# A change to a kernel

A Trainium2 kernel in raw Bass. Each change is traced through the code before it is run; then its result is given, and at the end why.

## The inputs

From the reference program:

~~~python
D_MODEL = 1024
BATCH = 1
SEQ = 512
DEPTH = 2
A_HEADS = 8
A_HEAD_DIM = 64
IDX_HEADS = 8
IDX_DIM = 64
TOPK_MAX = 256
B_HEADS = 8
Q_RANK = 256
KV_RANK = 128
NOPE_DIM = 64
ROPE_DIM = 32
V_DIM = 64
ROPE_THETA = 10000.0
NUM_BUCKETS = 32
MAX_DISTANCE = 128
D_FF = 2816
CONV_WIDTH = 3
Q_BLOCK = 128
LN_EPS = 1e-5
RMS_EPS = 1e-6
DEEPNORM_ALPHA = (2 * DEPTH) ** 0.25
DEEPNORM_BETA = (8 * DEPTH) ** -0.25
A_WIDTH = A_HEADS * A_HEAD_DIM
B_WIDTH = B_HEADS * V_DIM
SPLIT_SIZES = (A_WIDTH, A_WIDTH, A_WIDTH, IDX_HEADS * IDX_DIM, IDX_DIM, IDX_HEADS,
               Q_RANK, KV_RANK, ROPE_DIM, D_MODEL, D_MODEL)
IN_WIDTH = sum(SPLIT_SIZES)
CHUNK = 64
N_A_LAYERS = DEPTH // 2
N_B_LAYERS = DEPTH - N_A_LAYERS
RET_HEADS = 8
RET_QK_DIM = D_MODEL // RET_HEADS
RET_V_DIM = 2 * RET_QK_DIM
RET_QK_WIDTH = RET_HEADS * RET_QK_DIM
RET_WIDTH = RET_HEADS * RET_V_DIM
RET_IN_WIDTH = 2 * RET_QK_WIDTH + 2 * RET_WIDTH
DIFF_HEADS = 8
DIFF_V_DIM = 2 * DIFF_HEAD_DIM
EPS = 1e-6
def setup_inputs(seed=0):
    out = dict(first_inputs(seed))
    for name, value in second_inputs(seed + 1).items():
        if name != "x":
            out[name + "_2"] = value
    return out
def setup_inputs(seed=0):
    import zlib
    import numpy as np
    out = dict(_drawn_inputs(seed))
    spreads = {}
    factors = {'rel_bias': 8.0,
     'b_ada': 4.835,
     'q_norm_g': 8.0,
     'kv_norm_g': 8.0,
     'conv_b': 8.0,
     'kv_norm_2': 3.154,
     'lam_q2_2': 25.488,
     'lam_k2_2': 200.0,
     'sub_norm_b_2': 119.314,
     'lam_k1_2': 4.104}
    for name, (base, spread) in spreads.items():
        noise = np.random.default_rng([zlib.crc32(name.encode()), seed]).standard_normal(out[name].shape)
        drawn = base * np.exp(spread * noise) if base else spread * noise
        out[name] = jnp.asarray(drawn.astype(out[name].dtype))
    for name, factor in factors.items():
        out[name] = (out[name] * factor).astype(out[name].dtype)
    return out
~~~

## The kernel

This version passes the check below. Parts that the changes do not touch are left out, as marked.

~~~python
import math
from contextlib import ExitStack
import numpy as np
import concourse.bass as bass
from concourse import mybir
fp32 = mybir.dt.float32
fp32r = mybir.dt.float32r
bf16 = mybir.dt.bfloat16
i32 = mybir.dt.int32
ALU = mybir.AluOpType
ACT = mybir.ActivationFunctionType
P = 128
D = 1024
S = 512
DEPTH = 2
# ... lines 16 to 25 left out
ALPHA = (2 * DEPTH) ** 0.25
# ... lines 27 to 44 left out
C_ID, C_ONE, C_MEAN, C_TRI, C_INV, C_SGN, C_LNE, C_RMSE, C_SEL, C_HALF, C_HOT, C_THR, NC = (
# ... lines 46 to 83 left out
def build(nc, a):
    ctx = ExitStack()
    with ctx:
# ... lines 87 to 89 left out
        def sem(name):
            return ctx.enter_context(nc.semaphore(name))
# ... lines 92 to 107 left out
        par = [keep(f"par{i}", NP1) for i in range(DEPTH)]
        assert at - par_at >= 4 * S
        par2 = keep("par2", NP2)
        mod = [keep(f"mod{i}", 48) for i in range(DEPTH)]
# ... lines 112 to 123 left out
        ident, ones, mean_w = ck[:, C_ID:C_ID + P], ck[:, C_ONE:C_ONE + P], ck[:, C_MEAN:C_MEAN + P]
# ... lines 125 to 159 left out
        ht = [sb(f"ht{i}", [P, S], (187 + 2 * i) * KB) for i in range(2)]
# ... lines 161 to 198 left out
        on = [sb(f"on{i}", [P, 256], 90 * KB + 1024 * i) for i in range(2)]
# ... lines 200 to 223 left out
        banks = [ctx.enter_context(nc.psum_tensor(f"bank{i}", [P, 512], fp32)) for i in range(8)]
# ... lines 225 to 231 left out
        tile_evac = sem("tile_evac")
# ... lines 233 to 295 left out
        rest_done = sem("rest_done")
        rest_ready = sem("rest_ready")
# ... lines 298 to 318 left out
        dec_loaded = sem("dec_loaded")
        tab_loaded = sem("tab_loaded")
        sw_done = sem("sw_done")
        qk_ready = sem("qk_ready")
        rot = sem("rot")
        rs_done = sem("rs_done")
        wt_ready = sem("wt_ready")
        ro_done = sem("ro_done")
        r_var = sem("r_var")
        r_std = sem("r_std")
        r_inv = sem("r_inv")
        on_ready = sem("on_ready")
        rt_done = sem("rt_done")
        ry_mul = sem("ry_mul")
        ry_hi = sem("ry_hi")
        ry_lo = sem("ry_lo")
        lam_ready = sem("lam_ready")
        lam_exp = sem("lam_exp")
        wd_ready = sem("wd_ready")
        o_sq = sem("o_sq")
        o_norm = sem("o_norm")
        g2_tanh = sem("g2_tanh")
        ms_done = sem("ms_done")
        ms_ready = sem("ms_ready")
        ms_inv = sem("ms_inv")
# ... lines 344 to 349 stand in the diff
        xt_copied = sem("xt_copied")
        gain_loaded = sem("gain_loaded")
        fac_ready = sem("fac_ready")
        pool_c = sem("pool_chain")
        y_squared = sem("y_squared")
        yg_ready = sem("yg_ready")
        y_summed = sem("y_summed")
        y_scaled = sem("y_scaled")
        y_out = sem("y_out")
        stored = sem("stored")
        bias_dram = nc.dram_tensor("bias_scratch", [S // 4, H, 4, S], fp32, kind="Internal").ap()
        TILE_PRE = 4
        def tdone(l, t):
            return TILE_PRE + l * TILES + t + 1
        def slot_no(l, m):
            return l * SLOTS + m
        def hidx(l, which):
            return 2 * l + which
        units = [(i, h) for i in range(NB) for h in range(H)]
        NU = len(units)
        def aidx(l, kind):
            return 2 * l + 1 - kind
        def beside(counts, steps):
            plan = []
            for c in counts:
# ... lines 375 to 389 left out
        OUT_FIRST = (7, 4)
# ... lines 391 to 395 left out
        BIAS_BANKS = (2, 3, 6, 7)
# ... lines 397 to 399 left out
        def _(sp):
# ... lines 401 to 413 left out
            def weights_loop(l, m, count, src, at):
                with sp.Fori(0, count // 2) as it:
# ... lines 416 to 424 left out
            for i in range(DEPTH):
# ... lines 426 to 434 left out
            for l in range(DEPTH):
                ws = a["w_stream"][l]
                k = 24 * l + 8
                for m in range(SLOT_IDX, SLOT_QK + 1):
                    if l or m >= 2:
                        weights(l, m, a["w_ukv"][l] if m == SLOT_UKV else ws[m - (m > SLOT_UKV)])
                    for _ in range((0, 2, 0, 1, 2, 1, 1, 1, 1, 1, 0)[m]):
# ... lines 442 to 470 left out
                    sp.dma_start(bias_in[u % 4][:, 0:n], bias_dram[32 * i:32 * i + 32, h, :, 0:n]
                                 ).then_inc(bias_full[u % 4], 16)
                    if u in (4, 9, 17, 25):
                        m = SLOT_GB + 2 + (4, 9, 17, 25).index(u)
                        weights(l, m, ws[m - 1])
                for m in range(SLOT_BR + 2, SLOT_UP):
                    weights(l, m, ws[m - 1])
                    if m in (SLOT_BR + 2, SLOT_OUT, SLOT_OUT + 2):
                        if m == SLOT_BR + 2:
                            sp.wait_ge(tile_done, tdone(l, TILE_GB + 7))
                        k = 24 * l + 18 + m - SLOT_BR - 2
                        ada(k, ada_last)
                        ada(k + 1, ada_last)
                weights_loop(l, SLOT_UP, SLOT_DOWN - SLOT_UP, ws, SLOT_UP - 1)
                for f in range(KD + 1):
                    if f < KD:
                        for s in range(2):
                            weights(l, SLOT_DOWN + 2 * f + s, a["w_down"][l, 2 * f + s])
                    if l == 0 and f < 4:
                        if f == 0:
                            sp.wait_ge(tile_done, tdone(0, TILE_DOWN - 1))
                        for k in range(24 + 2 * f, 26 + 2 * f):
                            ada(k, ada_late)
            ws = a["w_stream2"]
            tab = a["consts2"]
            weights(2, 0, ws[0])
            weights(2, 1, ws[1])
            sp.wait_ge(std_done, 2 * DEPTH)
            sp.dma_start(rope[:, :], tab[:, D_RC:D_DC]).then_inc(tab_loaded, 16)
            sp.dma_start(mean_w, tab[:, D_SW1:D_SW2]).then_inc(tab_loaded, 16)
            weights(2, 2, ws[2])
            weights(2, 3, ws[3])
            sp.wait_ge(h_ready, KD * (hidx(2, 0) + 1))
            for h in range(2):
                sp.dma_start(decay_first[h][:, :], tab[:, D_DEC + h * S:D_DEC + (h + 1) * S]).then_inc(dec0_loaded, 16)
            weights_loop(2, 4, SLOT2_OUTA - 2, ws, 4)
            sp.wait_ge(tile_done, tdone(2, TILE2_OUTA - 1))
            sp.dma_start(decay[:, :, :], tab[:, D_DEC + 2 * S:ND].rearrange("p (h s) -> p h s", h=H - 2)
                         ).then_inc(dec_loaded, 16)
            sp.wait_ge(gate_scaled, 16)
            sp.dma_start(rope[:, :], tab[:, D_DC:D_SW1]).then_inc(tab_loaded, 16)
            sp.dma_start(mean_w, tab[:, D_SW2:D_BLK]).then_inc(tab_loaded, 16)
            sp.dma_start(causal, tab[:, D_BLK:D_DEC]).then_inc(tab_loaded, 16)
            weights_loop(2, SLOT2_OUTA + 2, SLOTS2 - SLOT2_OUTA - 2, ws, SLOT2_OUTA + 2)
            sp.wait_ge(h_ready, KD * (hidx(2, 2) + 1))
            sp.dma_start(gain_row[:, :], a["gain"]).then_inc(gain_loaded, 16)
            for g in range(2 * NB):
                at = slice(512 * (g % 2), 512 * (g % 2) + 512)
                sp.wait_ge(y_out, g + 1)
                sp.dma_start(a["out"][g // 2][:, at], xt[:, g // 2, at]).then_inc(stored, 16)
            sp.wait_ge(stored, 16 * 2 * NB)
        @block.gpsimd
        def _(pool):
            def lo_parts(r, cols):
                for at in range(0, cols, 512):
                    part = slice(at, min(at + 512, cols))
                    ins = nc.gpsimd.tensor_tensor(w_lo[r][:, part], w_raw[r][:, part], w_hi[r][:, part].bitcast(fp32),
                                                  ALU.subtract)
# ... lines 529 to 532 left out
            def lo_loop(first, count, cols):
                with pool.Fori(0, count // 2) as it:
# ... lines 535 to 537 left out
            def norm_sub(l, which):
                k = 2 * l + which
                pool.wait_ge(rest_ready, k + 1)
                pool.wait_ge(var_ready, k + 1)
                for f in range(3, KD):
                    if f == KD - 1:
                        pool.wait_ge(sq_used, KD * (k + 1))
                    nc.gpsimd.tensor_tensor(x[:, f, :], x[:, f, :], ht[0][:, :], ALU.subtract).then_inc(zs_ready, 1)
# ... lines 546 to 551 left out
            for l in range(DEPTH):
# ... lines 553 to 579 left out
            for U in range(NB * H):
# ... lines 581 to 583 left out
                nc.gpsimd.tensor_tensor(y_lo[at], yt[U % 2][:, :, :], y_hi[at].bitcast(fp32), ALU.subtract).then_inc(ry_lo, 1)
# ... lines 585 to 595 left out
            def chain(ins):
                nonlocal n_pool
                n_pool += 1
                ins.then_inc(pool_c, 1)
                pool.wait_ge(pool_c, n_pool)
# ... lines 601 to 607 left out
            def out_lo(i, c):
                at = (slice(None), slice(4 * c, 4 * c + 4), slice(i * P, (i + 1) * P))
                pool.wait_ge(ry_hi, NB * H + 2 * i + c + 1)
                nc.gpsimd.tensor_tensor(yo_lo[at], yd[c][:, :].rearrange("p (j q) -> p j q", j=4),
                                        yo_hi[at].bitcast(fp32), ALU.subtract).then_inc(ry_lo, 1)
            def out_weights(s):
                n = slot_no(2, SLOT2_OUTB + s)
                pool.wait_ge(w_hi_done, n + 1)
                for at in range(0, SLOT, 512):
                    part = slice(at, at + 512)
                    ins = nc.gpsimd.tensor_tensor(wo[2 * s - 3][:, part], w_raw[n % 2][:, part],
                                                  wo[2 * s - 4][:, part].bitcast(fp32), ALU.subtract)
# ... lines 620 to 641 left out
        def _(pe):
# ... lines 643 to 646 left out
            def mm3(out, w, cols, xh, xl, first, last):
                nc.tensor.matmul(out, w[0][:, cols], xh, start=first, stop=False)
                nc.tensor.matmul(out, w[0][:, cols], xl, start=False, stop=False)
                return nc.tensor.matmul(out, w[1][:, cols], xh, start=False, stop=last)
            def split(l, m):
                r = slot_no(l, m) % 2
                return w_hi[r], w_lo[r]
            def tile(out, w, at, xh, xl, ks, k0=0, first=True, last=True):
                for k in range(ks):
                    ins = mm3(out, w, slice(at + k * P, at + (k + 1) * P), xh[:, k0 + k, :], xl[:, k0 + k, :],
                              first and k == 0, last and k == ks - 1)
                return ins
            def tiles_loop(l, m, t, slots, after_slot=None):
                n = slot_no(l, m)
                with pe.Fori(0, slots // 2) as it:
                    for s in range(2):
                        pe.wait_ge(w_ready, it * 2 + (n + s + 1))
                        for q in range(2):
                            tt = t + 2 * s + q
                            pe.wait_ge(tile_evac, it * 4 + tdone(l, tt - 4))
                            tile(banks[tt % 4][:, :], split(l, m + s), q * D, h_hi, h_lo, KD).then_inc(tile_done, 1)
                        if after_slot:
                            after_slot(it, s)
            def ada_columns_at(first, count):
                for j in range(first, first + count):
# ... lines 672 to 677 stand in the diff
                for j in range(4 * halves):
                    ins = nc.tensor.matmul(banks[bank][:, j:j + 1],
                                           ada_acc[late][:, part + j // 4, (j % 4) * P:(j % 4 + 1) * P],
                                           ones[:, 0:1], start=True, stop=True)
                ins.then_inc(ada_sum, 1)
            pe.sem_inc(tile_done, TILE_PRE)
            pe.wait_ge(loaded, LOADS)
            pe.wait_ge(wb_ready, 1)
            def bias_unit(i, G):
                n = (i + 1) * P
                bank = banks[BIAS_BANKS[G % 4]]
                if G >= 4:
                    pe.wait_ge(bias_out, G - 3)
                pe.wait_ge(step_act, G + 1)
                pe.wait_ge(step_dve, G + 1)
                for part in range(3):
                    for g in range(4):
                        ins = nc.tensor.matmul(bank[32 * g:32 * g + 32, 0:n], wb[part][:, min(g, 1), :],
                                               step[G % 4][:, g, 0:n], start=(part == 0), stop=(part == 2))
                ins.then_inc(bias_mm, 1)
            def ada_slot(k):
                half, s = divmod(k, 2)
                pe.wait_ge(ada_first[k], 16)
                if s == 0 and half >= 2:
# ... lines 702 to 724 left out
            def attention(l, kind):
# ... lines 726 to 733 left out
                for t in range(NU + 6):
# ... lines 735 to 748 left out
                    if 2 <= t <= NU + 1:
# ... lines 750 to 758 left out
                        for b in range(i + 1):
                            ins = nc.tensor.transpose(banks[6 + u % 2][:, b * P:(b + 1) * P],
                                                      L[u % 3][:, b * P:(b + 1) * P], ident)
# ... lines 762 to 773 left out
                    if kind == 0 and t >= 5 and (t - 5) % H == H - 1:
# ... lines 775 to 778 left out
                        for j in range(4):
                            ins = nc.tensor.transpose(banks[2][:, j * P:(j + 1) * P], O[i % 2][:, j * P:(j + 1) * P],
                                                      ident)
# ... lines 782 to 785 left out
                        if k == 0:
                            wait_slot(l, m)
                            wait_bank(l, BESIDE_TILE[kind] + tt, 1 + kind)
                        ins = mm3(banks[2 + tt % 2 if kind else 3][:, :], split(l, m), cols, h_hi[:, k, :], h_lo[:, k, :],
                                  k == 0, k == KD - 1)
                        if k == KD - 1:
                            ins.then_inc(tile_done, 1)
            def stat(w, bank, src, f, first=0):
                return nc.tensor.matmul(banks[bank][:, :], w, src, start=(f == first), stop=(f == KD - 1))
            def by_token(bank, src):
                for b in range(NB):
                    ins = nc.tensor.matmul(banks[bank][:, b:b + 1], src[:, b * P:(b + 1) * P], mean_w[:, 0:1],
                                           start=True, stop=True)
                return ins
            def norm_early(l, which):
                k = 2 * l + which
                pe.wait_ge(zcsum_ready, k + 1)
                nc.tensor.matmul(banks[5][:, :], mean_w, ln_shift[:, :], start=True, stop=False)
                by_token(4, ln_shift)
                pe.wait_ge(sq_used, KD * k + 7)
                by_token(3, ln_mean).then_inc(early_done, 1)
            def norm_stats(l, which, f):
                k = 2 * l + which
                t = TILE_DOWN if which else TILE_OUT
                if f == 4:
# ... lines 811 to 826 stand in the diff
                    wait_bank(l, t + q)
                    tile(banks[(t + q) % 4][:, :], split(l, m), q * D, h_hi, h_lo, KD).then_inc(tile_done, 1)
            def first_slot(l, m, t, xh, xl, high, n_high, low, n_low, nbanks=4):
                w = split(l, m)
                wait_slot(l, m)
                for q in range(2):
                    wait_bank(l, t + q, nbanks)
                for k in range(KD + 1):
                    if k < KD:
                        pe.wait_ge(high, n_high + k + 1)
                        for q in range(2):
                            cols = slice(q * D + k * P, q * D + (k + 1) * P)
                            for part in range(2):
                                nc.tensor.matmul(banks[q][:, :], w[part][:, cols], xh[:, k, :],
                                                 start=(k == 0 and part == 0), stop=False)
                    if k:
                        pe.wait_ge(low, n_low + k)
                        for q in range(2):
                            ins = nc.tensor.matmul(banks[q][:, :], w[0][:, q * D + (k - 1) * P:q * D + k * P],
                                                   xl[:, k - 1, :], start=False, stop=(k == KD))
                            if k == KD:
                                ins.then_inc(tile_done, 1)
            for l in range(DEPTH):
                first_slot(l, SLOT_IDX, TILE_IDX, h_hi, h_lo, h_hid, KD * hidx(l, 0), h_ready, KD * hidx(l, 0))
                for m in range(1, 4):
# ... lines 852 to 854 left out
                    if m == 2:
                        pe.wait_ge(kr_ready, l + 1)
                        for b in range(NB):
                            ins = nc.tensor.transpose(banks[4][:, b * H:(b + 1) * H], iw_row[:, b * P:(b + 1) * P],
                                                      ident[0:H, 0:H])
# ... lines 860 to 863 left out
                def c_squares(j):
# ... lines 865 to 868 left out
                    nc.tensor.matmul(banks[2][:, :], ones, c_sq[j][:, :], start=(j != 1), stop=(j != 0)
# ... lines 870 to 922 left out
                for half in range(2):
                    w = split(l, SLOT_VA + half)
                    wait_slot(l, SLOT_VA + half)
                    if half:
                        pe.wait_ge(o_evac, NU * (A + 1))
                        pe.wait_ge(tile_evac, tdone(l, TILE_VA - 1))
                        for i in range(NB):
                            for j in range(4):
                                ins = nc.tensor.transpose(banks[i][:, j * P:(j + 1) * P], OM[i][:, j * P:(j + 1) * P], ident)
# ... lines 932 to 980 left out
                def down(f):
                    for s in range(2):
# ... lines 983 to 987 left out
                        elif f == 7:
# ... lines 989 to 1041 left out
            def mean_squares(bank, src):
                for b in range(NB):
                    ins = nc.tensor.matmul(banks[bank][:, b:b + 1], src[:, b * P:(b + 1) * P], ones[:, 0:1], start=True,
                                           stop=True)
                ins.then_inc(ms_done, 1)
            def token_rows(number):
                pe.wait_ge(ms_inv, number)
                for b in range(NB):
                    ins = nc.tensor.matmul(banks[6][:, b * P:(b + 1) * P], ln_tok[:, 12 + b:13 + b].broadcast_to([P, P]), ident,
                                           start=True, stop=True)
                ins.then_inc(ms_rep, 1)
            swap_loop(2, SLOT2_Q, TILE2_Q, 8, qk[:, :, :, :].rearrange("p h w s -> p (h w) s"), 0, mean_w, 0, 2)
            values_loop(SLOT2_V, TILE2_V, 4)
            pe.wait_ge(sq_used, KD * (2 * DEPTH + 1))
# ... lines 1056 to 1079 left out
            def ret_transpose(U):
# ... lines 1081 to 1083 left out
                for j in range(2):
                    ins = nc.tensor.transpose(banks[2 + U % 2][:, j * P:(j + 1) * P],
                                              on[U % 2][:, j * P:(j + 1) * P], ident)
# ... lines 1087 to 1098 left out
            for h in range(H):
                for i in range(NB):
                    ret_values(h, i)
                    if NB * h + i >= 2:
                        ret_transpose(NB * h + i - 2)
                    if i == 1 and h + 1 < H:
                        ret_scores(h + 1)
                    if h >= 2 and i % 2:
                        out_part(0, (2 * (h - 2) + i // 2,))
            pe.wait_ge(wt_ready, NB * H)
            out_part(1, range(0, 2))
            ret_transpose(NB * H - 2)
            out_part(1, range(2, 4))
            ret_transpose(NB * H - 1)
            out_part(0, range(12, 16))
            out_part(1, range(4, 16))
            def out_a(f, it=0):
                pe.wait_ge(w_ready, it * 2 + (slot_no(2, SLOT2_OUTA + f) + 1))
                pe.wait_ge(tile_evac, it * 2 + tdone(2, TILE2_OUTA + f - 2))
                tile(banks[f % 2][:, :], split(2, SLOT2_OUTA + f % 2), 0, y_hi, y_lo, 16).then_inc(tile_done, 1)
            e0 = KD * (2 * DEPTH + 1)
            with pe.Fori(0, 3) as it:
                for q in range(2):
                    out_a(2 + q, it)
            pe.wait_ge(sq_used, e0 + KD)
# ... lines 1124 to 1130 stand in the diff
                    w = split(2, SLOT2_V2 + 2 * g + half)
                    wait_slot(2, SLOT2_V2 + 2 * g + half)
                    for b in range(NB):
                        if half == 0:
                            wait_bank(2, TILE2_V2 + 4 * g + b)
                        for k in range(4):
                            kk = 4 * half + k
                            ins = mm3(banks[b][:, :], (h_hi[:, kk, b * P:(b + 1) * P], h_lo[:, kk, b * P:(b + 1) * P]),
                                      slice(0, P), w[0][:, k * 512:(k + 1) * 512], w[1][:, k * 512:(k + 1) * 512],
                                      kk == 0, kk == KD - 1)
                        if half:
                            ins.then_inc(tile_done, 1)
                        elif b == NB - 1:
                            ins.then_inc(half_done, 1)
                        if b % 2:
                            f = 4 * g + 2 * half + b // 2
                            if f == 0:
                                pe.wait_ge(qk_ready, 2 + 24)
                                pe.wait_ge(x_ready, KD * 2 * DEPTH + 3)
                                pe.wait_ge(x_pool, KD - 3)
                            if f >= 2:
                                pe.wait_ge(xt_copied, f - 1)
                            for c in range(NB):
                                ins = nc.tensor.transpose(banks[4 + f % 2][:, c * P:(c + 1) * P], x[:, f, c * P:(c + 1) * P],
                                                          ident)
                            ins.then_inc(xt_done, 1)
                    if g == 0 and half == 0:
                        pe.wait_ge(sq_used, KD * (2 * DEPTH + 3))
# ... lines 1159 to 1161 left out
            swap_loop(2, SLOT2_Q2, TILE2_Q2, 4, q2, 24, mean_w, 2, 5)
# ... lines 1163 to 1174 left out
            UB = 2 * DEPTH * NU
# ... lines 1176 to 1195 left out
            def out_turn(i, c):
                bank = 7 if i == NB - 1 and c else 2
# ... lines 1198 to 1200 left out
                if bank == 2 and i + c:
                    pe.wait_ge(ry_mul, NB * H + 2 * i + c)
                for j in range(4):
                    ins = nc.tensor.transpose(banks[bank][:, j * P:(j + 1) * P],
                                              O2[i % 2][:, (4 * c + j) * P:(4 * c + j + 1) * P], ident)
# ... lines 1206 to 1208 left out
            for t in range(NU + 3):
# ... lines 1210 to 1218 left out
                if 2 <= t <= NU + 1:
# ... lines 1220 to 1224 left out
                    for b in range(i + 1):
                        ins = nc.tensor.transpose(banks[6 + u % 2][:, b * P:(b + 1) * P],
                                                  PD[u % 2][:, b * P:(b + 1) * P], ident)
# ... lines 1228 to 1243 left out
                for _ in range(1 if 20 <= t < 28 else 2 if t in (NU, NU + 1) else 0):
# ... lines 1245 to 1252 left out
        def _(act):
# ... lines 1254 to 1256 left out
            def chain(ins):
                nonlocal n_act
                n_act += 1
                ins.then_inc(act_c, 1)
                act.wait_ge(act_c, n_act)
            def split_hi(l, m, cols=SLOT):
                n = slot_no(l, m)
                act.wait_ge(w_full[n % 2], 16 * (n // 2 + 1))
                A_(w_hi[n % 2][:, 0:cols], w_raw[n % 2][:, 0:cols], ACT.Copy).then_inc(w_hi_done, 1)
            def split_hi_loop(it, l, m):
                n = slot_no(l, m)
                act.wait_ge(w_full[n % 2], it * 16 + 16 * (n // 2 + 1))
                A_(w_hi[n % 2][:, :], w_raw[n % 2][:, :], ACT.Copy).then_inc(w_hi_done, 1)
# ... lines 1270 to 1292 left out
            for i, G in BIAS_UNITS:
# ... lines 1294 to 1296 left out
                if G in (10, 18, 23, 28):
                    half = (10, 18, 23, 28).index(G)
                    act.wait_ge(ada_row, half + 1)
                    A_(ada_rows[half][:, :], banks[4 + half % 2][:, :], ACT.Copy).then_inc(ada_copied, 1)
# ... lines 1301 to 1307 left out
            def evac(l, t, out, nb=4, **how):
                act.wait_ge(tile_done, tdone(l, t))
                return A_(out, banks[t % nb][:, :], how.pop("func", ACT.Copy), **how)
            def outputs(kind, Ai, i, bank):
                act.wait_ge(yt_done, Ai * NB + i + 1)
                out = (yb_hi if kind else qa)[:, :, i * P:(i + 1) * P]
                A_(out, bank[:, :].rearrange("p (j q) -> p j q", j=4), ACT.Copy).then_inc(yt_hi, 1)
            def softmax(l, kind):
# ... lines 1316 to 1318 left out
                for t in range(NU + 8):
                    tt = ended(kind, t - 1)
                    if tt is not None:
                        act.wait_ge(tile_done, tdone(l, BESIDE_TILE[kind] + tt))
                        if kind:
                            out, scale = (qa[:, tt, :], HD ** -0.5) if tt < 4 else (ka[:, tt - 4, :], 1.0)
                            A_(out, banks[2 + tt % 2][:, :], ACT.Copy, scale=scale).then_inc(tile_evac, 1)
                        else:
                            A_(gates_b[:, tt, :], banks[3][:, :], ACT.Copy).then_inc(tile_evac, 1)
# ... lines 1328 to 1333 left out
                    if 2 <= t <= NU + 1:
                        u = t - 2
                        U = Ai * NU + u
                        n = (units[u][0] + 1) * P
                        act.wait_ge(t_done, U + 1)
                        if U >= 2:
                            act.wait_ge(pv_done, U - 1)
                        A_(PT[u % 2][:, 0:n], banks[6 + u % 2][:, 0:n], ACT.Copy).then_inc(pt_evac, 1)
                    if tt is not None and tt % 2:
                        split_hi(l, (SLOT_QK if kind else SLOT_GB) + tt // 2 + 2)
                    if kind == 0 and t >= 6 and (t - 6) % H == H - 1:
                        outputs(kind, Ai, (t - 6) // H, banks[2])
            def norm_tile(l, which, t, f, split_after=None):
                k = 2 * l + which
                if f == 0:
                    A_(ln_tok[:, 12:13], ln_eps, ACT.Sqrt)
                if split_after and f < 7:
                    act.wait_ge(tile_done, tdone(l, t + f))
                    split_hi(l, *split_after)
                for j in ((), (), (), (), (0, 1), (2, 3), (4, 5, 6), (7,))[f]:
                    if j < 4:
                        act.wait_ge(zc_ready, 4 * k + j + 1)
                    else:
                        act.wait_ge(tile_evac, tdone(l, t + j))
                    if k * KD + j >= 2:
                        act.wait_ge(sq_used, k * KD + j - 1)
# ... lines 1360 to 1369 stand in the diff
                    act.wait_ge(zn_ready, k * KD + j + 1)
                    A_(h_hi[:, j, :], banks[2 + j % 2][:, :], ACT.Identity, bias=ln_gb[:, 8 + j:9 + j]).then_inc(h_hid, 1)
                act.wait_ge(h_hid, KD * (k + 2))
            def x_shift(k, chunks):
                for f in chunks:
                    act.wait_ge(x_turned, KD * k + f + 1)
                    A_(x[:, f, :], x[:, f, :], ACT.Identity, bias=ln_ab[:, 8 + f:9 + f]).then_inc(x_ready, 1)
            for l in range(DEPTH):
                if l == 0:
                    for j in range(2, KD):
                        make_h(j)
                        if j == 3:
                            split_hi(0, 1)
                for t in range(8):
                    if t < 4:
                        evac(l, t, iq[:, t, :]).then_inc(tile_evac, 1)
                    elif t == 4:
                        act.wait_ge(tile_done, tdone(l, t))
                        A_(ik2[0:64, :], banks[0][0:64, :], ACT.Copy)
                        act.wait_ge(kr_ready, l + 1)
                        A_(ik2[64:128, :], banks[0][0:64, :], ACT.Copy).then_inc(tile_evac, 1)
                    else:
                        evac(l, t, c_raw[:, t - 5, :]).then_inc(tile_evac, 1)
                    if t % 2:
                        split_hi(l, SLOT_IDX + t // 2 + 2)
# ... lines 1395 to 1403 left out
                for u in range(len(PAIRS) + 1):
# ... lines 1405 to 1422 left out
                    if u == 7:
                        for j in range(3):
                            act.wait_ge(c_norm, 3 * l + j + 1)
                            A_(c_hi[:, j, :], c_raw[:, j, :], ACT.Copy).then_inc(c_hid, 1)
# ... lines 1427 to 1430 left out
                for pos, (what, j) in enumerate(UPS):
                    b = banks[pos % 4]
                    act.wait_ge(tile_done, tdone(l, TILE_UQ + pos))
                    if what == "q":
                        act.wait_ge(q_rope, H * l + j + 1)
                        A_(qm[0:64, j, :], b[0:64, :], ACT.Copy).then_inc(tile_evac, 1)
                        if j == H - 1:
                            split_hi(l, SLOT_UQ + 2)
                    else:
                        if j == 0:
                            act.wait_ge(ada_used, 2 * (12 * l + 9))
                        A_(km[0:64, 2 * j, :], b[0:64, :], ACT.Copy)
                        A_(km[0:64, 2 * j + 1, :], b[64:128, :], ACT.Copy).then_inc(tile_evac, 1)
# ... lines 1444 to 1450 left out
                for m in range(NB):
                    act.wait_ge(tile_done, tdone(l, TILE_VA + m))
                    A_(va[:, m, :], banks[4 + m][:, :], ACT.Copy).then_inc(tile_evac, 1)
# ... lines 1454 to 1457 left out
                for f in range(KD):
                    A_(gates_b[:, f, :], gates_b[:, f, :], ACT.Sigmoid).then_inc(sig_ready, 1)
                    if f < 4:
                        A_(h_hi[:, f, :], qa[:, f, :], ACT.Copy).then_inc(ys_hi, 1)
# ... lines 1462 to 1464 left out
                for f in range(KD + 1):
# ... lines 1466 to 1468 left out
                    if f < KD:
                        act.wait_ge(br_sum, l * KD + f + 1)
                        A_(m_hi[:, f, :], banks[f % 4][:, :], ACT.Copy).then_inc(br_hi, 1)
                        if l == 0:
                            A_(x[:, f, :], x[:, f, :], ACT.Copy, scale=ALPHA).then_inc(x_alpha, 1)
# ... lines 1474 to 1477 left out
                with act.Fori(0, KF // 2) as it:
                    for s in range(2):
# ... lines 1480 to 1494 left out
                        A_(u_hi[:, bass.ds(it * 2 + s, 1), :].rearrange("p o s -> p (o s)"), banks[4 + s][:, :], ACT.Copy
# ... lines 1496 to 1504 left out
            def take_h(chunks):
                for j in chunks:
                    act.wait_ge(h_tmp, j + 1)
                    A_(h_hi[:, j, :], ht[j % 2][:, :], ACT.Copy).then_inc(h_hid, 1)
            def raw_loop(m, t, slots, dst):
                with act.Fori(0, slots // 2) as it:
                    for q in range(4):
                        act.wait_ge(tile_done, it * 4 + tdone(2, t + q))
                        A_(dst[:, bass.ds(it * 4 + q, 1), :].rearrange("p o s -> p (o s)"), banks[q][:, :], ACT.Copy
# ... lines 1514 to 1525 left out
            for g in range(4):
                act.wait_ge(half_done, DEPTH * HALVES + g + 1)
                split_hi(2, SLOT2_V + 2 * g + 2)
                for f in range(4 * g, 4 * g + 4) if g < 2 else ():
                    x_shift(3, (f,))
                    act.wait_ge(x_ready, KD * 3 + f + 1)
                    act.wait_ge(sq_used, KD * 2 * DEPTH + f - 1)
# ... lines 1533 to 1538 left out
            def ret_hi(U):
                h, i = divmod(U, NB)
                act.wait_ge(ry_mul, U + 1)
                A_(y_hi[:, 2 * h:2 * h + 2, i * P:(i + 1) * P], yt[U % 2][:, :, :], ACT.Copy).then_inc(ry_hi, 1)
# ... lines 1543 to 1556 left out
            k0 = KD * (2 * DEPTH + 1)
            for f in range(KD):
                act.wait_ge(tile_done, tdone(2, TILE2_OUTA + f))
                act.wait_ge(sq_used, k0 + f - 1)
                bank = banks[OUT_FIRST[f] if f < 2 else f % 2]
                A_(sqp[f % 2][:, :], bank[:, :], ACT.Square, scale=1.0 / 32).then_inc(sq_ready, 1)
                A_(y2[:, f, :], bank[:, :], ACT.Copy).then_inc(tile_evac, 1)
                split_hi(2, SLOT2_OUTA + f + 2)
            for f in range(KD):
                if f < 3:
                    act.wait_ge(x_ready, KD * 2 * DEPTH + f + 1)
# ... lines 1568 to 1573 left out
                A_(h_hi[:, f, :], banks[2 + f % 2][:, :], ACT.Copy).then_inc(h_hid, 1)
            raw_loop(SLOT2_K2, TILE2_K2, 4, k2)
            for f in range(KD):
                act.wait_ge(sq_used, KD * (2 * DEPTH + 2) + f - 1)
                A_(sq[f % 2][:, :], x[:, f, :], ACT.Square, scale=1.0 / 32).then_inc(sq_ready, 1)
            def xt_copy(f):
                act.wait_ge(xt_done, f + 1)
                A_(xt[:, :, f * P:(f + 1) * P], banks[4 + f % 2][:, :].rearrange("p (b q) -> p b q", b=NB), ACT.Copy
                   ).then_inc(xt_copied, 1)
            for g in range(2):
                xt_copy(4 * g)
                xt_copy(4 * g + 1)
                act.wait_ge(half_done, DEPTH * HALVES + 4 + g + 1)
# ... lines 1587 to 1601 left out
            UB = 2 * DEPTH * NU
# ... lines 1603 to 1608 left out
            def out_hi(i, c):
                act.wait_ge(ry_mul, NB * H + 2 * i + c + 1)
                A_(yo_hi[:, 4 * c:4 * c + 4, i * P:(i + 1) * P],
                   yd[c][:, :].rearrange("p (j q) -> p j q", j=4), ACT.Copy).then_inc(ry_hi, 1)
            for t in range(NU + 4):
# ... lines 1614 to 1626 left out
                if 2 <= t <= NU + 1:
# ... lines 1628 to 1632 left out
                    A_(PT2[u % 2][:, 0:n], banks[6 + u % 2][:, 0:n], ACT.Copy).then_inc(pt_evac, 1)
# ... lines 1634 to 1645 left out
                if t in (18, 22):
# ... lines 1647 to 1649 left out
                    A_(wo[0 if t == 18 else 2][:, :], w_raw[n % 2][:, :], ACT.Copy).then_inc(w_hi_done, 1)
# ... lines 1651 to 1659 left out
        def _(dve):
# ... lines 1661 to 1664 left out
            def chain(ins):
                nonlocal n_dve
                n_dve += 1
                ins.then_inc(dve_c, 1)
                dve.wait_ge(dve_c, n_dve)
# ... lines 1670 to 1675 left out
            chain(V.tensor_scalar(qpos[:, :], qpos[:, :], selc[:, C_THR - C_SEL:C_THR - C_SEL + 1], None, ALU.subtract))
            V.tensor_scalar(qhalf[:, :], qpos[:, :], 0.5, None, ALU.add).then_inc(q_ready, 1)
            chain(V.tensor_tensor(relr[:, :], relb[:, 0:8], relb[:, 8:16], ALU.subtract))
            for part in range(3):
# ... lines 1680 to 1686 left out
                if part < 2:
                    chain(V.tensor_tensor(relr[:, :], relr[:, :], relf[:, :], ALU.subtract))
# ... lines 1689 to 1697 left out
            def ada_halves(number, count, late, part, bank):
                acc = banks[bank][:, :]
                with dve.Fori(0, count) as it:
# ... lines 1701 to 1750 left out
            def angles():
                chain(V.tensor_scalar(ang[0][r, :], posf[r, :], ck[r, C_INV:C_INV + 1], None, ALU.mult))
                chain(V.tensor_scalar(ang[1][r, :], ang[0][r, :], 1.0 / (2.0 * math.pi), magic, ALU.mult, ALU.add))
                chain(V.tensor_scalar(ang[1][r, :], ang[1][r, :], magic, None, ALU.subtract))
# ... lines 1755 to 1761 left out
            def first_lo(j):
# ... lines 1763 to 1768 left out
                V.tensor_tensor(h_lo[:, j, :], banks[4 + j % 2][:, :], f32(h_hi[:, j, :]), ALU.subtract).then_inc(h_ready, 1)
# ... lines 1770 to 1812 left out
            def outputs(l, i):
                dve.wait_ge(yt_hi, aidx(l, 1) * NB + i + 1)
                at = (slice(None), slice(0, 4), slice(i * P, (i + 1) * P))
                V.tensor_tensor(yb_lo[at], banks[i][:, :].rearrange("p (j q) -> p j q", j=4), f32(yb_hi[at]), ALU.subtract
# ... lines 1817 to 1830 left out
            def topk_step(i, step):
# ... lines 1832 to 1835 left out
                elif step < TOPK // 8:
# ... lines 1837 to 1840 left out
            def residual(l, which, t, f):
# ... lines 1842 to 1852 left out
                elif f < 4:
# ... lines 1854 to 1865 left out
                    ins = V.tensor_tensor(out, x[:, f, :], x[:, f - 1, :] if f in (1, 5) else total, ALU.add)
                    if f in (3, 6):
                        ins.then_inc(zsum_ready if f == 3 else zcsum_ready, 1)
                    else:
                        chain(ins)
                for j in {4: (1,), 5: (2, 3), 6: (4, 5, 6)}.get(f, ()):
                    dve.wait_ge(sq_ready, KD * k + j + 1)
                    if j > 1:
                        dve.wait_ge(sq_used, KD * k + j)
                    V.tensor_tensor(banks[7][:, :] if j < 6 else ln_mean[:, :], ln_sq[j % 2][:, :], banks[7][:, :], ALU.add
                                    ).then_inc(sq_used, 2 if j == 1 else 1)
            def affine(l, which):
                k = 2 * l + which
                g, b = (P_LN1G, P_LN1B) if which == 0 else (P_LN2G, P_LN2B)
                if k == 2 * DEPTH - 1:
                    V.tensor_tensor(ln_gb[:, 0:8], par[l][:, g:g + 8], par2[:, Q_PRE:Q_PRE + 8], ALU.mult)
                    V.tensor_copy(ln_ab[:, :], par[l][:, g:g + 16])
                    V.tensor_tensor(ln_gb[:, 8:16], par[l][:, b:b + 8], par2[:, Q_PRE:Q_PRE + 8], ALU.mult).then_inc(gb_ready, 1)
                    return
                m, at = (mod[l], 24) if which == 0 else (mod[l + 1], 0)
                dve.wait_ge(ada_mod, 3 * l + 3 + which)
                V.tensor_tensor(ln_gb[:, 0:8], par[l][:, g:g + 8], m[:, at + 8:at + 16], ALU.mult)
                chain(V.tensor_tensor(ln_gb[:, 8:16], par[l][:, b:b + 8], m[:, at + 8:at + 16], ALU.mult))
                V.tensor_scalar(ln_ab[:, :], par[l][:, g:g + 16], ALPHA, None, ALU.mult)
                V.tensor_tensor(ln_gb[:, 8:16], ln_gb[:, 8:16], m[:, at:at + 8], ALU.add).then_inc(gb_ready, 1)
# ... lines 1891 to 1914 stand in the diff
                                               ALU.mult, ALU.mult).then_inc(zn_ready, 1)
                    if f:
                        j = f - 1
                        dve.wait_ge(h_hid, KD * (k + 1) + j + 1)
                        V.scalar_tensor_tensor(h_lo[:, j, :], banks[2 + j % 2][:, :], ln_gb[:, 8 + j:9 + j], f32(h_hi[:, j, :]),
                                               ALU.add, ALU.subtract).then_inc(h_ready, 1)
            def x_turn(k):
                for f in range(KD):
                    V.scalar_tensor_tensor(x[:, f, :], x[:, f, :], ln_ab[:, f:f + 1], banks[6][:, :], ALU.mult, ALU.mult
                                           ).then_inc(x_turned, 1)
            dve.wait_ge(ada_mod, 1)
            for j in range(KD):
                first_lo(j)
            angles()
            dve.wait_ge(bias_out, 8 * NB)
            for l in range(DEPTH):
                ada_halves(12 * l + 4, 1, 0, 0, 7)
                dve.wait_ge(tile_done, tdone(l, 4))
                V.tensor_copy(iw_row[:, :], banks[0][96:96 + H, :])
                V.tensor_copy(kr_raw[64:96, :], banks[0][64:96, :]).then_inc(kr_ready, 1)
                if l == 0:
                    dve.wait_ge(rope_ready, 1)
                    chain(V.tensor_scalar(rope[64:128, S:2 * S], rope[64:128, S:2 * S], ck[64:128, C_SGN:C_SGN + 1], None,
                                          ALU.mult))
                ada_halves(12 * l + 5, 1, 0, 1, 7)
# ... lines 1940 to 1945 left out
                for u, (i, p) in enumerate(PAIRS):
# ... lines 1947 to 1974 left out
                    if u == 9:
                        for j in range(3):
                            dve.wait_ge(c_hid, 3 * l + j + 1)
                            V.tensor_tensor(c_lo[:, j, :], c_raw[:, j, :], f32(c_hi[:, j, :]), ALU.subtract
# ... lines 1979 to 2003 left out
                for f in range(KD):
# ... lines 2005 to 2007 left out
                    if f < 4:
                        dve.wait_ge(ys_hi, 4 * l + f + 1)
                        V.tensor_tensor(h_lo[:, f, :], qa[:, f, :], f32(h_hi[:, f, :]), ALU.subtract).then_inc(ys_lo, 1)
# ... lines 2011 to 2013 left out
                for f in range(KD + 1):
# ... lines 2015 to 2019 left out
                    if f:
                        dve.wait_ge(br_hi, l * KD + f)
                        V.tensor_tensor(m_lo[:, f - 1, :], banks[(f - 1) % 4][:, :], f32(m_hi[:, f - 1, :]), ALU.subtract
# ... lines 2023 to 2031 left out
                with dve.Fori(0, KF // 2) as it:
                    for s in range(2):
# ... lines 2034 to 2051 left out
                        V.tensor_tensor(u_lo[:, j, :].rearrange("p o s -> p (o s)"), banks[4 + s][:, :],
                                        f32(u_hi[:, j, :].rearrange("p o s -> p (o s)")), ALU.subtract).then_inc(u_ready, 1)
# ... lines 2054 to 2065 left out
            def rms_h(which, gain):
                for j in range(KD + 1):
                    if j < KD:
                        dve.wait_ge(h_ready, KD * hidx(2, which) + j - 1)
                        V.scalar_tensor_tensor(ht[j % 2][:, :], x[:, j, :], par2[:, gain + j:gain + j + 1], banks[6][:, :],
                                               ALU.mult, ALU.mult).then_inc(h_tmp, 1)
                    if j:
# ... lines 2073 to 2075 left out
                        V.tensor_tensor(h_lo[:, j - 1, :], ht[(j - 1) % 2][:, :], f32(h_hi[:, j - 1, :]), ALU.subtract
# ... lines 2077 to 2087 left out
            def square_sum(total, src, base, count):
                for f in range(count):
                    dve.wait_ge(sq_ready, base + f + 1)
                    dve.wait_ge(sq_used, base + f)
                    V.tensor_tensor(total[:, :], total[:, :], src[f % 2][:, :], ALU.add
                                    ).then_inc(sq_used, 1 + (KD - count if f == count - 1 else 0))
# ... lines 2094 to 2098 left out
            square_sum(rstd, sq, KD * 2 * DEPTH, KD)
# ... lines 2100 to 2153 left out
            square_sum(ssum, sqp, KD * (2 * DEPTH + 1), KD - 1)
# ... lines 2155 to 2159 left out
            def normed(f):
                if f >= 4:
                    dve.wait_ge(x_pool if f == KD - 1 else x_ready, 1 if f == KD - 1 else KD * 2 * DEPTH + f - 3)
# ... lines 2163 to 2167 left out
            def key_lo(j):
                dve.wait_ge(h_hid, KD * hidx(2, 1) + j + 1)
                V.tensor_tensor(h_lo[:, j, :], banks[2 + j % 2][:, :], f32(h_hi[:, j, :]), ALU.subtract).then_inc(h_ready, 1)
# ... lines 2171 to 2184 left out
            square_sum(rstd, sq, KD * (2 * DEPTH + 2), KD)
# ... lines 2186 to 2201 left out
            chain(V.tensor_tensor(small[:, 4:5], small[:, 2:3], small[:, 3:4], ALU.subtract))
            chain(V.tensor_scalar(small[:, 4:5], small[:, 4:5], LAMBDA_INIT, -1.0, ALU.add, ALU.mult))
            UB = 2 * DEPTH * NU
# ... lines 2205 to 2209 left out
            def out_gate(i, c):
# ... lines 2211 to 2213 left out
                dve.wait_ge(yt_done, 2 * DEPTH * NB + 2 * i + c + 1)
# ... lines 2215 to 2217 left out
            for t in range(NU + 3):
# ... lines 2219 to 2243 left out
                if 3 <= t <= NU + 2:
# ... lines 2245 to 2247 left out
                    if h == 0 and i >= 2:
                        dve.wait_ge(yt_done, 2 * DEPTH * NB + 2 * (i - 1))
# ... lines 2250 to 2274 left out
def kernel(x, c, positions, rel_bias, w_ada, b_ada, w_in, q_norm_g, w_uq, kv_norm_g, w_ukv, w_branch_a, w_branch_b,
# ... lines 2276 to 2285 left out
    def slots(t):
        n, _, k = t.shape
# ... lines 2288 to 2293 left out
    for l in range(DEPTH):
# ... lines 2295 to 2326 left out
    before = np.concatenate([np.zeros((1, H), f), rel[:-1]])
# ... lines 2328 to 2348 left out
~~~

## The check

Each version is built for the chip and then run in the instruction-level simulator with its race detector on. The run must end, and the outputs must be finite and agree with the reference within bounds. A version can fail by a data race, a semaphore race, a deadlock, NaN or inf, wrong values, a read of memory that it has not written, or a refusal by the build. The simulator fills memory that was never written with NaN and refuses most reads of bytes that still belong to an earlier tile. The race detector takes semaphore waits and drains, with what follows from them, as order. Queue order serves between TensorE's matmuls and transposes, except in the row-tile case below; on another engine it does not order a compute instruction's write after an earlier compute instruction's read, whatever the distance. It also counts as data races, when nothing orders them, two engines on one PSUM bank and 32-partition quadrant, reads included; two matmuls from different row tiles of one tiling mode into one bank and quadrant; and two Pool instructions in which different Q7 cores both read or both write the same 16 partitions, the cores being counted from each operand's start partition. A wait on an engine's compute instruction covers its earlier compute instructions. Most reads of SBUF or PSUM bytes last written under another tensor's name are refused, padding included.

## Change 1, to the kernel above

~~~diff
--- before.py
+++ after.py
@@ -344,6 +344,7 @@
         ms_rep = sem("ms_rep")
         gate_scaled = sem("gate_scaled")
         y_normed = sem("y_normed")
+        centred = sem("centred")
         x_pool = sem("x_pool")
         h_scaled = sem("h_scaled")
         xt_done = sem("xt_done")
@@ -672,6 +673,9 @@
                     ins = nc.tensor.matmul(banks[7][:, j:j + 1], ada_acc[0][:, j // 4, (j % 4) * P:(j % 4 + 1) * P],
                                            ones[:, 0:1], start=True, stop=True)
                 return ins
+            def keep_warm(bank, count):
+                for _ in range(count):
+                    nc.tensor.matmul(banks[bank][:, 0:P], ones, ident, start=True, stop=True)
             def ada_group(first, halves, late, bank):
                 pe.wait_ge(ada_used, 2 * (first + halves))
                 part = first % 12 - 4 if first % 12 else 0
@@ -811,16 +815,19 @@
                     pe.wait_ge(zsum_ready, k + 1)
                     nc.tensor.matmul(banks[4][:, :], mean_w, ln_rstd[:, :], start=True, stop=True).then_inc(mean_done, 1)
                 elif f == 7:
+                    pe.wait_ge(tile_evac, tdone(l, t + 6))
+                    keep_warm(0, 3)
                     pe.wait_ge(tile_evac, tdone(l, t + 7))
-                    nc.tensor.matmul(banks[5][:, :], mean_w, x[:, 7, :], start=False, stop=True).then_inc(rest_done, 1)
                     by_token(2, x[:, 7, :]).then_inc(tok_done, 1)
                     pe.wait_ge(sq_ready, KD * (k + 1))
                     by_token(7, ln_sq[1]).then_inc(sq_used, 1)
+                    nc.tensor.matmul(banks[5][:, :], mean_w, x[:, 7, :], start=False, stop=True).then_inc(rest_done, 1)
                     pe.wait_ge(inv_ready, k + 1)
                     for b in range(NB):
                         ins = nc.tensor.matmul(banks[6][:, b * P:(b + 1) * P], ln_tok[:, 8 + b:9 + b].broadcast_to([P, P]),
                                                ident, start=True, stop=True)
                     ins.then_inc(rep_done, 1)
+                    keep_warm(0, 5)
             def slot_tiles(l, m, t):
                 wait_slot(l, m)
                 for q in range(2):
@@ -1124,7 +1131,9 @@
             mean_squares(5, ssum)
             pe.wait_ge(sq_ready, e0 + KD)
             mean_squares(7, sqp[1])
+            keep_warm(3, 4)
             token_rows(2)
+            keep_warm(5, 10)
             swap_loop(2, SLOT2_K2, TILE2_K2, 4, k2, 16, mean_w, 1, 5)
             for g in range(2):
                 for half in range(2):
@@ -1360,10 +1369,10 @@
                     A_(ln_sq[j % 2][:, :] if j else banks[7][:, :], x[:, j, :], ACT.Square).then_inc(sq_ready, 1)
             def norm_tail(l, which, split_after):
                 k = 2 * l + which
-                act.wait_ge(rest_done, k + 1)
-                A_(ht[0][:, :], banks[5][:, :], ACT.Copy).then_inc(rest_ready, 1)
                 act.wait_ge(var_ready, k + 1)
                 A_(ln_tok[:, 4:8], ln_tok[:, 4:8], ACT.Sqrt, bias=ln_eps).then_inc(std_done, 1)
+                act.wait_ge(centred, k + 1)
+                A_(ht[0][:, :], banks[5][:, :], ACT.Copy).then_inc(rest_ready, 1)
                 split_hi(l, *split_after)
                 act.wait_ge(gb_ready, k + 1)
                 for j in range(KD):
@@ -1891,24 +1900,26 @@
             def norm_tail(l, which):
                 k = 2 * l + which
                 def centre(f):
-                    chain(V.tensor_tensor(x[:, f, :], x[:, f, :], banks[5][:, :], ALU.subtract))
-                dve.wait_ge(rest_ready, k + 1)
-                centre(0)
+                    chain(V.tensor_tensor(x[:, f, :], x[:, f, :], ht[0][:, :], ALU.subtract))
                 dve.wait_ge(tok_done, k + 1)
                 chain(V.tensor_tensor(ln_tok[:, 0:4], banks[2][:, 0:4], ln_tok[:, 0:4], ALU.add))
                 chain(V.tensor_tensor(ln_tok[:, 0:4], ln_tok[:, 0:4], ln_tok[:, 0:4], ALU.mult))
                 chain(V.tensor_tensor(ln_tok[:, 0:4], ln_tok[:, 0:4], ln_tok[:, 8:12], ALU.subtract))
                 dve.wait_ge(sq_used, KD * (k + 1))
                 V.tensor_tensor(ln_tok[:, 4:8], banks[7][:, 0:4], ln_tok[:, 0:4], ALU.subtract).then_inc(var_ready, 1)
-                centre(1)
                 dve.wait_ge(std_done, k + 1)
                 V.reciprocal(ln_tok[:, 8:12], ln_tok[:, 4:8]).then_inc(inv_ready, 1)
-                centre(2)
+                dve.wait_ge(rest_done, k + 1)
+                V.tensor_tensor(x[:, 0, :], x[:, 0, :], banks[5][:, :], ALU.subtract).then_inc(centred, 1)
+                dve.wait_ge(centred, k + 1)
                 dve.wait_ge(rep_done, k + 1)
                 for f in range(KD + 1):
                     if f < KD:
                         if f >= 3:
                             dve.wait_ge(zs_ready, 5 * k + f - 2)
+                        elif f:
+                            dve.wait_ge(rest_ready, k + 1)
+                            centre(f)
                         if f >= 2:
                             dve.wait_ge(h_ready, KD * (k + 1) + f - 1)
                         V.scalar_tensor_tensor(banks[2 + f % 2][:, :], x[:, f, :], ln_gb[:, f:f + 1], banks[6][:, :],
~~~

### Trace

1. The diff, in order.
 - New semaphore `centred`.
 - New PE helper `keep_warm(bank, count)`: matmuls of `ones` by `ident` into `banks[bank][:, 0:P]`, start and stop both True, no increment.
 - `norm_stats`, f == 7: a wait on `tile_evac` at t+6 and `keep_warm(0, 3)` are added. The bank 5 matmul (reads `mean_w` and `x[:, 7, :]`, increments `rest_done`) moves below the two `by_token` calls. `keep_warm(0, 5)` follows `rep_done`.
 - Before `swap_loop(2, SLOT2_K2, ...)`: `keep_warm(3, 4)` before `token_rows(2)` and `keep_warm(5, 10)` after it.
 - ACT `norm_tail`: the Sqrt with `std_done` goes first; the copy of bank 5 to `ht[0]` comes after a wait on `centred` instead of `rest_done`.
 - DVE `norm_tail`: chunk 0 is centred from bank 5 after `rest_done`, chunks 1 and 2 from `ht[0]` after `rest_ready`.

2. `keep_warm` operands. `ones` and `ident` are [128, 128] slices of `ck`, already used as matmul operands. The output is 128 fp32 columns, 512 bytes, inside one 2 KiB bank. By the Trainium skill's PSUM page, start=True clears the has-written bits of that whole bank, so an open accumulation group in the same bank would be harmed. The open group here is bank 5 (`norm_early`, stop=False), while f == 7 uses bank 0.

3. Is bank 0 free at `keep_warm(0, 3)`? The tiles of this stage sit on banks f % 2, so t+6 sits on bank 0 and t+7 on bank 1. `tile_evac` at `tdone(l, t + 6)` then covers t+6, the last tile on bank 0. Lines inside `down` that would name its banks are left out. The five later matmuls precede the next tile in PE's own queue, and DVE's tail writes banks 2 and 3 only. No printed conflict.

4. `keep_warm(3, 4)` and `keep_warm(5, 10)`. Bank 5 holds `mean_squares(5, ssum)`; `token_rows(2)` waits `ms_inv` before the ten matmuls, so the consumer of those sums has reached the inverse. The next user, `swap_loop(..., 5)`, is on PE. Bank 3 is dirtied before `token_rows(2)`, whose `ms_rep` covers earlier PE work; the row that waits on it is left out. Nothing printed breaks.

5. Can the tail deadlock? For k = 0: PE issues `by_token(2)` (`tok_done`), waits `sq_ready` at 8, issues `by_token(7)` (`sq_used`), then the bank 5 matmul (`rest_done` = 1), then waits `inv_ready` 1. DVE gives `var_ready` 1, ACT gives `std_done` 1, DVE gives `inv_ready` 1, then waits `rest_done` 1, subtracts, increments `centred` to 1. ACT then copies and gives `rest_ready` 1; Pool needs `rest_ready` and `var_ready`; DVE takes it at f = 1. No cycle. For k = 3 all targets are 4, each having one increment per k.

6. Bank 5 sharing and `ht[0]`. DVE reads bank 5 before `centred`, and ACT reads it after `act.wait_ge(centred, k + 1)`, so the two reads never overlap. DVE's `centre(1)` and `centre(2)` read `ht[0]` after `rest_ready`. The next write of `ht[0]`, at k+1, waits `centred` at k+2, a later DVE instruction that covers these reads. Chunk 0 is read by the f = 0 product after DVE's own wait on `centred`. Closed.

7. What did the moved waits order besides this? Earlier, ACT waited `rest_done` before the Sqrt, so `std_done` implied that the bank 5 matmul had finished. PE's order also placed that matmul before the `sq_used` increment. Both facts are gone: `std_done` now follows `var_ready`, which follows `sq_used` at KD*(k+1), incremented by `by_token(7, ln_sq[1])`. The matmul with `mean_w` comes after that increment.

8. Who relies on `std_done`? SP: `sp.wait_ge(std_done, 2 * DEPTH)`, then `sp.dma_start(rope[:, :], ...)`, then `sp.dma_start(mean_w, tab[:, D_SW1:D_SW2])`. 2 * DEPTH = 4, and `std_done` is raised once per k = 0, 1, 2, 3, so the value 4 is k = 3 (l = 1, which = 1). The printed chain is: PE `by_token(7)` → `sq_used` 32 → DVE `var_ready` 4 → ACT `std_done` 4 → SP DMA into `mean_w`. The bank 5 matmul of k = 3, `nc.tensor.matmul(banks[5][:, :], mean_w, x[:, 7, :], ...)`, is on no edge of that chain.

9. Does something else order the DMA after it? The waits that follow the matmul include DVE's `rest_done`, then `centred`, `rep_done`, `rest_ready`, `h_ready`. SP's wait on `h_ready` at KD * (hidx(2, 0) + 1) comes after the `mean_w` DMA, too late. Before `std_done`, SP issues `weights(2, 0, ws[0])` and `weights(2, 1, ws[1])`, whose waits are left out; two-slot buffering asks only that raw slots two back were split. ACT's tail split stands after the `centred` wait and is for a later slot. The weights printed after the DMA cannot order it. No edge remains.

10. Is it the same memory? `mean_w` is `ck[:, C_MEAN:C_MEAN + P]`, the stationary operand of the matmul, [128, 128], and the DMA overwrites the same slice. PE queue order alone, without a wait that covers that matmul, means nothing to SP. By the Trainium skill's architecture page engines run in parallel and synchronise only through semaphores. In time the matmul probably reads its weights before the DMA's bytes land, but the race detector goes by order. The `rope` DMA does not touch the matmul's operands.

11. Weighing. `keep_warm` leaves no printed fault, and the ACT and DVE reordering closes through `centred` and `rest_ready`. The remaining fault holds on every schedule: the last layer norm's matmul reading `mean_w` and the SP DMA refilling `mean_w` are unordered, since `std_done` no longer implies `rest_done`. The values would likely stay right, so the forecast is a data race on `mean_w` in SBUF between TensorE's read and the DMA's write.

Verdict before the run: it fails with a data race (chance of passing: 8 in 100).

### Result

The version failed with a data race.

~~~text
RaceCondition: Single-core race (core 0)
WRITE(ck_58) without proper synchronization with prior op READ(ck_58) which is PE instruction #7329, but this WRITE is only synchronized with PE instructions through #7328. The current op is SDMA packets on HWDGE queue of SP (qSPDynamicHW) engines 0,1,2,3,4,5,6,7,8,9,10,11,12,13,14,15 (#301 on engine 0).
Prior Instruction I-8482 :  PE Matmult out=[dt.float32@bank5_set:[[512, 128], [1, 512]]] in=[dt.float32@x_49_set+3584:[[4096, 128], [1, 512]], dt.float32@ck_58_set+256:[[900, 128], [1, 128]]] start_tensor_calc=False stop_tensor_calc=True tile_size=(128, 128) tile_position=(0, 0)  update:S[rest_done]++1
Current Instruction I-834 :  SP DMACopy out=[dt.float32@ck_58_set+256:[[900, 128], [1, 128]]] in=[dt.float32@consts2_set+2048:[[6912, 128], [1, 128]]] queue=qSPDynamicHW mode=Copy oob_is_err=True cce_op=AluOpType.bypass single_packet=False ant_dge_precooked=True  update:S[tab_loaded]+=16
~~~

## Trying a fix

Steps 7 to 10 found this. PE #7329, whose READ of `ck_58` increments `rest_done`, is one past the #7328 that SP's WRITE covers through `std_done`. SP needs `rest_done` at 4 before the D_SW1 load of `mean_w`; PE's new order can stay.

~~~diff
--- before.py
+++ after.py
@@ -499,4 +499,5 @@
             sp.wait_ge(std_done, 2 * DEPTH)
             sp.dma_start(rope[:, :], tab[:, D_RC:D_DC]).then_inc(tab_loaded, 16)
+            sp.wait_ge(rest_done, 2 * DEPTH)
             sp.dma_start(mean_w, tab[:, D_SW1:D_SW2]).then_inc(tab_loaded, 16)
             weights(2, 2, ws[2])
~~~

`rest_done` rises once per norm, k = 0 to 3, so 4 means that the last bank 5 matmul has read `mean_w`, and PE's earlier reads with it. That matmul waits for evacuations and squares of the same norm, not for anything SP issues after the new wait, so no cycle forms. The later `mean_w` load follows `gate_scaled`. The remaining risk is a hidden race from `keep_warm` on banks 3 or 5, whose earlier readers are partly left out. Chance of passing: 87 in 100.

The patched version passed the check.

The pass confirms that the wait on `rest_done` orders the first refill of `mean_w`, and no second fault showed; the patched version was not run on a chip. The patch cures the fault and keeps every line of change 1. It gives up some freedom on SP: this load and what SP issues after it stay behind the last bank 5 matmul. The same wait could also stand beside the one on `std_done`, before the `rope` load.

## Why change 1 failed

The deciding rule, from the check's text, is that a wait on an engine's compute instruction covers its earlier compute instructions, not later ones.

The kernel before the change was protected at least twice: the matmul preceded the `sq_used` increment on PE, and ACT's Sqrt stood behind `rest_done`.

On a chip nothing orders the two either. The matmul issues without a further wait while the DMA sits behind DVE, ACT and SP, so corruption is improbable in time; not run.

The trace in hindsight. The forecast was right, and steps 7 to 9 decided it.

Step 5 is false in "For k = 3 all targets are 4, each having one increment per k": `sq_ready` and `sq_used` are awaited at 32, and `zs_ready` up to 20, five per k. No deadlock follows.

Step 6's "The next write of `ht[0]`, at k+1" fails for k = 3, whose printed next writer is DVE's `rms_h`.

Steps 3, 4 and 9 rested partly on left-out waits. The failing run settles step 9's doubt about them; the patched version's pass supports the `keep_warm` steps, in the simulator only.

To carry over. When an instruction moves below a semaphore increment on its own queue, or a wait on it moves later on another engine, list every distant consumer of that chain, here a DMA that refills a constant the matmul reads, and check that some chain of waits still orders the consumer after the instruction.
